# A change to a kernel

A Trainium2 kernel in raw Bass. Each change is traced through the code before it is run; then its result is given, and at the end why.

## The inputs

From the reference program:

~~~python
D_MODEL = 1024
BATCH = 1
SEQ = 1024
DEPTH = 1
DEC_BATCH = 8
DEC_SEQ = 4
PAST_LEN = 512
PAGE_SIZE = 128
HEAD_DIM = 64
MIX_W = D_MODEL
RW_W = MIX_W // 2
ATT_W = MIX_W - RW_W
RW_HEADS = RW_W // HEAD_DIM
ATT_HEADS = ATT_W // HEAD_DIM
IDX_HEADS = 4
IDX_DIM = 64
MAX_TOPK = 256
Q_BLOCK = 128
W_LORA = 64
A_LORA = 64
G_LORA = 128
GN_EPS = 64e-5
LN_EPS = 1e-5
D_FF = 11 * D_MODEL // 4
CONV_W = 3
NUM_BUCKETS = 32
MAX_DISTANCE = 128
DEEPNORM_ALPHA = (2 * DEPTH) ** 0.25
DEEPNORM_BETA = (8 * DEPTH) ** -0.25
SHIFT_COLS = 3 * RW_W + W_LORA + A_LORA + G_LORA
ATT_COLS = 3 * ATT_W + IDX_HEADS * IDX_DIM + IDX_DIM + IDX_HEADS
IN_COLS = SHIFT_COLS + ATT_COLS
kernel_name = 'rwkv7_dsa_hybrid_step'
~~~

The reference program's inputs, by name, type and shape:

~~~text
x_prompt: float32 [1, 1024, 1024]
x_sample: float32 [8, 4, 1024]
cache_k: float32 [1, 40, 128, 8, 64]
cache_v: float32 [1, 40, 128, 8, 64]
cache_kidx: float32 [1, 40, 128, 64]
page_table: int32 [8, 4]
state_wkv: float32 [1, 8, 8, 64, 64]
state_shift: float32 [1, 8, 1, 1792]
state_conv: float32 [1, 8, 2, 2816]
rel_bias: float32 [32, 8]
w_in: float32 [1, 1024, 3652]
shift_mu: float32 [1, 1792]
rw_w0: float32 [1, 512]
rw_w_up: float32 [1, 64, 512]
rw_a0: float32 [1, 512]
rw_a_up: float32 [1, 64, 512]
rw_g_up: float32 [1, 128, 512]
rw_k_k: float32 [1, 512]
rw_k_a: float32 [1, 512]
rw_r_k: float32 [1, 8, 64]
rw_gn_g: float32 [1, 512]
rw_gn_b: float32 [1, 512]
w_out: float32 [1, 1024, 1024]
ln1_g: float32 [1, 1024]
ln1_b: float32 [1, 1024]
ffn_w_up: float32 [1, 1024, 5632]
ffn_conv_w: float32 [1, 3, 2816]
ffn_conv_b: float32 [1, 2816]
ffn_w_down: float32 [1, 2816, 1024]
ln2_g: float32 [1, 1024]
ln2_b: float32 [1, 1024]
~~~

## The kernel

This version passes the check below. Parts that the changes do not touch are left out, as marked.

~~~python
import math
from contextlib import ExitStack
import numpy as np
import concourse.bass as bass
from concourse import mybir
F32 = mybir.dt.float32
F16 = mybir.dt.float16
I32 = mybir.dt.int32
U32 = mybir.dt.uint32
ALU = mybir.AluOpType
ACT = mybir.ActivationFunctionType
AX = mybir.AxisListType
P = 128
DM = 1024
T = 1024
NB, NT = 8, 4
NS = NB * NT
TOK = T + NS
KT = DM // P
D = 64
H = 8
# ... lines 22 to 33 left out
NBUCKET = 32
BIG = 1.0e30
CH3 = TOK // 3
SLAB = 256
XS, WSC = 16.0, 256.0
UN = 1.0 / (XS * WSC)
# ... lines 40 to 45 left out
MX0 = XT0 + KT * TOK
WR0 = MX0 + KT * TOK
NRING, NSTAGE = 4, 2
SW = KT * SLAB
# ... lines 50 to 62 left out
        self.names, self.by, self.nth = {}, [], []
# ... lines 64 to 114 left out
    def token_rows(slab, by, first=1, ahead=None):
# ... lines 116 to 284 left out
def t5_bucket(dist):
# ... lines 286 to 288 left out
    return np.where(n < 16, n, np.minimum(large, NBUCKET - 1))
def constants():
    r = np.arange(P)
# ... lines 292 to 301 left out
    c["sels"] = (r[:, None] // IH == np.arange(NS)[None, :]).astype(f)
    c["hirep"] = np.zeros((P, P), f)
    c["hirep"][:32] = (np.arange(P)[None, :] % 32 == np.arange(32)[:, None])
# ... lines 305 to 310 left out
    c["sum4"] = (r[:, None] % NS == np.arange(NS)[None, :]).astype(f)
# ... lines 312 to 314 left out
for _name, _a in CONSTS.items():
    CONST_AT[_name] = (N_CONST, _a.shape[1])
    N_CONST += _a.shape[1]
N_PAR = 42 + 4 * FT + RWT * NB + FT * NB * 2
def rconstants():
    r = np.arange(P)
    f = np.float32
    j, t = r[:, None] % C, np.arange(C)[None, :]
    before, upto = j < t, j <= t
# ... lines 324 to 328 left out
    c["eye2"] = (r[:, None] % D == np.arange(D)[None, :]).astype(f)
    c["cen"] = (np.eye(P) - (r[:, None] // D == r[None, :] // D) / D).astype(f)
    j, t = r[:, None] % NS, np.arange(NS)[None, :]
# ... lines 332 to 335 left out
    c["bsel"] = (j // NT == np.arange(NB)[None, :]).astype(f)
# ... lines 337 to 339 left out
for _name, _a in RCONSTS.items():
    RCONST_AT[_name] = (N_RCONST, _a.shape[1])
    N_RCONST += _a.shape[1]
def step_kernel(nc, i, o):
    ctx = ExitStack()
    with ctx:
        arena = ctx.enter_context(nc.sbuf_tensor("arena", [P, END], F32))
        banks = [ctx.enter_context(nc.psum_tensor(f"bank{n}", [P, 512], F32)) for n in range(8)]
        def sem(name):
            return ctx.enter_context(nc.semaphore(name))
        def words(at, *shape):
            n = int(np.prod(shape))
            a = arena[:, at:at + n]
            if len(shape) == 2:
                return a.rearrange("p (a b) -> p a b", b=shape[1])
            if len(shape) == 3:
                return a.rearrange("p (a b c) -> p a b c", b=shape[1], c=shape[2])
            if len(shape) == 4:
                return a.rearrange("p (a b c d) -> p a b c d", b=shape[1], c=shape[2], d=shape[3])
            return a
        def halves(at, *shape):
            n = int(np.prod(shape))
            a = arena[:, at:at + n // 2].bitcast(F16)
            if len(shape) == 2:
                return a.rearrange("p (a b) -> p a b", b=shape[1])
            return a
        XH, XL = halves(XT0, KT, TOK), halves(XT0 + KT * TOK // 2, KT, TOK)
        half = KT // 2 * TOK
        MXH = [halves(MX0 + q * half, KT // 2, TOK) for q in range(2)]
        MXL = [halves(MX0 + q * half + half // 2, KT // 2, TOK) for q in range(2)]
        WH = [halves(WR0 + s * SW, KT, SLAB) for s in range(NRING)]
        WL = [halves(WR0 + s * SW + SW // 2, KT, SLAB) for s in range(NRING)]
        STG = [words(WS0 + s * SW, KT * SLAB) for s in range(NSTAGE)]
# ... lines 373 to 376 left out
        def const(*shape):
            at = cursor[0]
            cursor[0] += int(np.prod(shape))
            assert cursor[0] <= G0
            return words(at, *shape)
        CON = const(N_CONST)
        def con(name, *shape):
            at, n = CONST_AT[name]
            a = CON[:, at:at + n]
            if len(shape) == 2:
                return a.rearrange("p (a b) -> p a b", b=shape[1])
# ... lines 388 to 399 left out
        RB = const(2, H)
# ... lines 401 to 410 left out
        RWST = words(IX0 + NIX, 4, CH3)
        SIX = words(IX0 + NIX + 4 * CH3, LS)
        ATS = IX0 + NIX + 4 * CH3 + LS
# ... lines 414 to 417 left out
        QI = words(MX0 + half, 2, TOK)
        KI = words(MX0 + half + 2 * TOK, TOK)
        WIT = words(MX0 + half + 3 * TOK, TOK)
        XF = words(G0, KT, TOK)
        OHT = words(G0 + KT * TOK, 3 * P)
        OHS = words(G0 + KT * TOK + 3 * P, NT, LS)
        RBI = words(G0 + KT * TOK + 3 * P + NT * LS, NT, H * NT)
        RBW = words(G0 + KT * TOK + 3 * P + NT * LS + NT * H * NT, H, P)
        BST = words(IX0, H, 3 * P)
        assert H * 3 * P <= NIX and KT * TOK + 3 * P + NT * LS + NT * H * NT + H * P <= IX0 - G0
        KIP = words(G0 + HP * TOK, NB // 2, PAST)
        QIB = words(G0 + HP * TOK + NB // 2 * PAST, NB // 2, 2 * NT * IH)
        SRL = words(G0 + HP * TOK + NB // 2 * PAST + P, LS)
        PTB = arena[0:1, ATS + 768:ATS + 768 + NB * PG].bitcast(I32)
        PB = words(XT0, 2, 2, T)
        PT = words(XT0 + 4 * T, 2, T)
        MB = words(ATS + 800, 2, 2, 2 * P)
        RSB, RBS, OS = (words(ATS + 800 + 8 * P + 2 * P * k, 2, P) for k in range(3))
        assert ATS + 800 + 14 * P <= END
        MXC = words(ATS, H * TQ, 4)
        NMX = words(ATS + 4 * H * TQ, H * TQ)
        SUM = words(ATS + 5 * H * TQ, H * TQ)
        PARTV = words(ATS, SLAB)
        SKB = [words(WR0 + q * SW, PG, HP, P) for q in range(4)]
        SVB = [words(WR0 + q * SW, PG, H * D) for q in range(4)]
        SP = words(WS0, 2, LS)
        SPT = words(WS0 + 2 * LS, 5, P)
        QBD = words(WS0 + 2 * LS + 5 * P, NB, HP, H * NT)
        AOS = words(WS0 + 2 * LS + 5 * P + NB * HP * H * NT, HP, NS)
# ... lines 447 to 454 stand in the diff
        filled = sem("filled")
        freed = {"act": sem("freed_by_act"), "dve": sem("freed_by_dve")}
        dve_chain, act_chain, pool_chain = sem("dve_chain"), sem("act_chain"), sem("pool_chain")
        tables_ready = sem("tables_ready")
        index_read = sem("index_read")
        kip_in = sem("kip_in")
        kit_out, v_out = sem("kit_out"), sem("v_out")
        pt_in = sem("pt_in")
        qib_ready = sem("qib_ready")
        srl_weighted = sem("srl_weighted")
        bias_out, bias_in = sem("bias_out"), sem("bias_in")
        wis_out, wis_in = sem("wis_out"), sem("wis_in")
        rwst_out = [sem(f"rwst_out{q}") for q in range(4)]
        outs_done = sem("outs_done")
        mask_ready = sem("mask_ready")
        mb_ready, mb_used = sem("mb_ready"), sem("mb_used")
        probs_ready = sem("probs_ready")
        negmax_ready, rsum_ready = sem("negmax_ready"), sem("rsum_ready")
        rsum_spread, heads_hi, heads_lo = sem("rsum_spread"), sem("heads_hi"), sem("heads_lo")
        qbd_ready = sem("qbd_ready")
# ... lines 475 to 513 left out
        def bc(a, n):
            return a.unsqueeze(1).broadcast_to([a.shape[0], n, a.shape[1]])
        def bcl(a, n):
            return a.unsqueeze(2).broadcast_to([a.shape[0], a.shape[1], n])
        def sample_attention_tensor(pe, mm, kind, g):
# ... lines 519 to 543 left out
            def values(g):
# ... lines 545 to 551 left out
                for q in range(4):
                    s = slice(32 * q, 32 * q + 32)
# ... lines 554 to 572 left out
        def sample_attention_scalar(act, kind, g):
# ... lines 574 to 589 left out
            if kind == "sheads":
                b = wait_job(act, ("sat", g))
                for h in range(H):
                    s = slice(D * (h % 2), D * (h % 2) + D)
# ... lines 594 to 596 left out
                if g == 1:
                    emptied(act, ("sat", 1))
                    act.activation(MXH[1][:, :, T:TOK], AOS, ACT.Copy, scale=XS).then_inc(aos_hi, 1)
        def sample_attention_vector(dve, link, kind, g):
# ... lines 601 to 612 left out
            if kind == "sheads" and g == 1:
                dve.wait_ge(aos_hi, 1)
                dve.scalar_tensor_tensor(MXL[1][:, :, T:TOK], AOS, XS, MXH[1][:, :, T:TOK], ALU.mult,
                                         ALU.subtract).then_inc(aos_lo, 1)
        def sample_queries(dve, link):
            dve.wait_ge(slab_lo, SL_OUT)
            link(dve.memset(QBD, 0.0))
            for hp in range(HP):
                for s2 in range(2):
                    s, h = slice(D * s2, D * s2 + D), 2 * hp + s2
# ... lines 623 to 634 left out
        def region(*shape):
            at = cursor[0]
            cursor[0] += int(np.prod(shape))
            return words(at, *shape)
# ... lines 639 to 654 left out
        assert 7680 + HT + HT // 2 <= KT * TOK
        WAUP = words(MX0 + half - 2 * TOK // 2, H * D)
# ... lines 657 to 700 left out
        def rcon(name, *shape):
            at, n = RCONST_AT[name]
            a = RC[:, at:at + n]
            return a.rearrange("p (a b) -> p a b", b=shape[1]) if len(shape) == 2 else a
        MSM, ML, M0T, EYE2 = rcon("msm"), rcon("ml", 5, C), rcon("m0t"), rcon("eye2")
        CEN, ZMSK, ZAM, EYE32, BSEL = (rcon(n) for n in ("cen", "zmsk", "zam", "eye32", "bsel"))
        BOTH = (slice(0, D), slice(D, P))
# ... lines 708 to 770 left out
        def rw_tensor(pe, mm, out_halves):
            low = {"zw": (BOTH[0], 0, WAUP), "za": (BOTH[1], 0, WAUP), "zg": (slice(0, P), 1, GUP)}
# ... lines 773 to 800 left out
            def score_products(i, bp):
                bs = [open_bank(pe, ("sm", i, bp, h)) for h in range(2)]
                for k in range(2):
                    for m in range(2):
                        t = slice(P * (2 * bp + k) + C * m, P * (2 * bp + k) + C * m + C)
# ... lines 806 to 811 left out
            def am(i):
                bs = [open_bank(pe, ("am", i, h)) for h in range(2)]
                for k in range(4):
                    for m in range(2):
                        t = slice(P * k + C * m, P * k + C * m + C)
# ... lines 817 to 944 left out
            def out(_, t):
                out_halves(SL_OUT, range(4, KT), (t,))
            rows_of = lambda h4: slice(NS * h4, NS * h4 + NS)
# ... lines 948 to 1088 left out
        def rw_scalar(act, link, split):
# ... lines 1090 to 1111 left out
            def gate(i):
                c = slice(i // 2, i // 2 + 1)
# ... lines 1114 to 1177 left out
            def fo(i, n):
# ... lines 1179 to 1181 left out
                act.activation(MXH[0][:, i // 2, HT * (i % 2):HT * (i % 2) + HT], NORM[i][4], ACT.Copy, scale=XS).then_inc(fo_hi, 1)
# ... lines 1183 to 1238 left out
            def zfo(_):
                act.wait_ge(zfo_ready, 1)
                act.activation(MXH[0][:, :, T:TOK], ZFO, ACT.Copy, scale=XS).then_inc(zfo_hi, 1)
# ... lines 1242 to 1249 left out
        def rw_vector(dve, link):
# ... lines 1251 to 1289 left out
            def km(i):
                c = slice(i // 2, i // 2 + 1)
# ... lines 1292 to 1327 left out
            def xi(i):
# ... lines 1329 to 1333 left out
                dve.tensor_tensor(x, bc(EYE2, 8), x, ALU.subtract).then_inc(xi_ready, 1)
            def level_update(i, l):
# ... lines 1336 to 1338 left out
                for e in range(2):
# ... lines 1340 to 1342 left out
                    dve.tensor_tensor(own, own, new, ALU.subtract).then_inc(freed["dve"], 1)
# ... lines 1344 to 1378 left out
            def fo(i, n):
                c = slice(i // 2, i // 2 + 1)
# ... lines 1381 to 1389 left out
            def mxl(i):
                t = slice(HT * (i % 2), HT * (i % 2) + HT)
# ... lines 1392 to 1394 left out
                link(dve.scalar_tensor_tensor(MXL[0][:, i // 2, t], NORM[i][4], XS, MXH[0][:, i // 2, t], ALU.mult, ALU.subtract))
# ... lines 1396 to 1398 left out
            def zshift(_):
# ... lines 1400 to 1405 left out
                link(dve.tensor_tensor(ZP, ZP, ZR, ALU.subtract))
# ... lines 1407 to 1413 left out
            def zscan(_):
                dve.wait_ge(zg_ready, 1)
                link(dve.tensor_tensor_scan(flat(ZLL), ZRES, flat(ZA[:, 0:4]), 0.0, ALU.mult, ALU.add))
                dve.tensor_tensor(ZE3, ZLL, ZA[:, 0:4], ALU.subtract).then_inc(zll_ready, 1)
# ... lines 1418 to 1439 left out
            def zsm(_):
# ... lines 1441 to 1446 left out
                dve.tensor_tensor(ZIN, bc(EYE32, 2), ZSM[:, :, 0, :], ALU.subtract).then_inc(zin_ready, 1)
# ... lines 1448 to 1460 left out
            def zy(_):
# ... lines 1462 to 1467 left out
                dve.sem_inc(zy_ready, 1)
# ... lines 1469 to 1483 left out
            def zmxl(_):
                dve.wait_ge(zfo_ready, 1)
                dve.wait_ge(zfo_hi, 1)
                dve.scalar_tensor_tensor(MXL[0][:, :, T:TOK], ZFO, XS, MXH[0][:, :, T:TOK], ALU.mult, ALU.subtract).then_inc(z_done, 1)
# ... lines 1488 to 1524 left out
        PARTO = words(G0 + (TQ + 3) * DM, 2, SLAB)
# ... lines 1526 to 1529 left out
        SIL = words(UP0 + 3 * UPW, UPW)
        HF = words(UP0 + 4 * UPW, 2, TOK)
# ... lines 1532 to 1536 left out
        PARTD = words(UP0 + 3 * DM, 2, SLAB)
        assert (TQ + 3) * DM + 2 * SLAB <= UP0 - G0 and 3 * DM + 2 * SLAB <= END - UP0
# ... lines 1539 to 1553 left out
        def late_sync(sp, load_slab):
# ... lines 1555 to 1558 left out
            sp.dma_start(LN1P.rearrange("p a b -> p (a b)"), i["ln1"].broadcast_to([P, 2 * DM])).then_inc(ln1_in, 16)
# ... lines 1560 to 1576 left out
            sp.dma_start(LN2P.rearrange("p a b -> p (a b)"), i["ln2"].broadcast_to([P, 2 * DM])).then_inc(ln2_in, 16)
# ... lines 1578 to 1583 left out
        def late_tensor(pe, mm, rows, cols, sample_part, sample_sum, token_rows, out_halves):
# ... lines 1585 to 1623 left out
            def down(n, g, t):
# ... lines 1625 to 1629 left out
                out = b[:, SLAB * odd:SLAB * odd + SLAB]
                for k in range(kn):
                    hi, lo = HH[f0 + k][:, P * t:P * t + P], HL[f0 + k][:, P * t:P * t + P]
                    for m, (a, x) in enumerate(((hi, WH[r]), (hi, WL[r]), (lo, WH[r]))):
# ... lines 1634 to 1638 left out
            def down_part(n, g):
# ... lines 1640 to 1642 left out
                for k in range(kn):
                    hi, lo = HH[f0 + k][:, T:TOK], HL[f0 + k][:, T:TOK]
                    for m, (a, x) in enumerate(((hi, WH[r]), (hi, WL[r]), (lo, WH[r]))):
                        i = 3 * (f0 + k) + m
                        s = slice(NS * (i % 4), NS * (i % 4) + NS)
                        last = mm(b[s, 0:SLAB], a, x[:, k, :], i < 4, i >= 3 * FT - 4)
                if g == last_g:
                    last.then_inc(filled, 1)
            def down_sum(n):
                emptied(pe, ("dp", n))
                b = open_bank(pe, ("dn", n, TQ))
                mm(b[0:NS, 0:SLAB], SUM4, PARTD[:, n % 2, :], True, True).then_inc(filled, 1)
            for n in range(3):
                for g, kn in enumerate(DN_G):
                    pe.wait_ge(slab_lo, SL_DN + len(DN_G) * n + g + 1)
# ... lines 1658 to 1664 left out
            pe.wait_ge(slab_lo, NSLAB)
# ... lines 1666 to 1673 left out
        def late_scalar(act, link, split):
            for w in (SL_OUT + 2, SL_OUT + 3, SL_UP, SL_UP + 1):
                split(w)
            for kind, t in ln1_order():
                if kind == "part":
                    continue
                if kind == "up":
                    f, n = t
                    b = wait_job(act, ("col", SL_UP + f, 0, n))
                    act.activation(UPB[:, f % 2, 2 + CH3 * n:2 + CH3 * n + CH3], b[:, 0:CH3], ACT.Copy, scale=UN).then_inc(freed["act"], 1)
# ... lines 1684 to 1689 left out
                for q in range(2):
                    b = wait_job(act, ("t1", t, q))
                    act.activation(XH[:, 4 * q:4 * q + 4, P * t:P * t + tn],
                                   b.rearrange("p (k t) -> p k t", k=4)[:, :, 0:tn], ACT.Copy, scale=XS).then_inc(x1_hi, 1)
            split(SL_UP + 2)
            split(SL_UP + 3)
            for f in range(FT):
# ... lines 1697 to 1701 left out
                for n in range(2 if f < UP_EARLY else 0, 3):
                    b = wait_job(act, ("col", w, 0, n))
                    if n < 2:
                        act.activation(u[:, 2 + CH3 * n:2 + CH3 * n + CH3], b[:, 0:CH3], ACT.Copy,
                                       scale=UN).then_inc(freed["act"], 1)
                    else:
                        act.activation(u[:, 2 + 2 * CH3:2 + T], b[:, 0:T - 2 * CH3], ACT.Copy, scale=UN)
                        act.activation(sampled_up(u, 2, NT), b[:, T - 2 * CH3:CH3].rearrange("p (b t) -> p b t", t=NT),
# ... lines 1710 to 1717 left out
                act.activation(HH[f], HF[:, f % 2, :], ACT.Copy, scale=XS).then_inc(hh_ready, 1)
# ... lines 1719 to 1725 left out
        def layer_norm(dve, link, x, done, par):
            tn = x.shape[0]
# ... lines 1728 to 1731 left out
            link(dve.scalar_tensor_tensor(x, x, LNS[0:tn, 12:13], par[0:tn, 0, :], ALU.subtract, ALU.mult))
# ... lines 1733 to 1735 left out
        def late_vector(dve, link):
            dve.wait_ge(resid_in, 16)
            def residual(n, t):
                tn = P if t < TQ else NS
                b = wait_job(dve, ("row", SL_OUT + n, t))
                x = X1[0:tn, t, SLAB * n:SLAB * n + SLAB]
                dve.scalar_tensor_tensor(x, b[0:tn, 0:SLAB], UN / ALPHA, x, ALU.mult, ALU.add).then_inc(freed["dve"], 1)
            def part(n):
# ... lines 1744 to 1746 left out
                dve.tensor_copy(PARTO[:, n % 2, :], b[:, 0:SLAB]).then_inc(freed["dve"], 1)
# ... lines 1748 to 1755 left out
            for kind, t in ln1_order():
# ... lines 1757 to 1769 left out
                for q in range(2):
                    b = wait_job(dve, ("t1", t, q))
                    dve.wait_ge(x1_hi, 2 * t + q + 1)
                    s = (slice(None), slice(4 * q, 4 * q + 4), slice(P * t, P * t + tn))
                    dve.scalar_tensor_tensor(XL[s], b.rearrange("p (k t) -> p k t", k=4)[:, :, 0:tn], XS, XH[s],
                                             ALU.mult, ALU.subtract).then_inc(freed["dve"], 1)
            link(dve.memset(UPB[:, :, 0:2], 0.0))
            for f in range(FT):
# ... lines 1778 to 1792 left out
                for n in range(3):
                    b = wait_job(dve, ("col", w, 1, n))
                    c0 = CH3 * n
                    cn = CH3 if n < 2 else T - 2 * CH3
                    ins = dve.scalar_tensor_tensor(HF[:, f % 2, c0:c0 + cn], b[:, 0:cn], UN, SIL[:, c0:c0 + cn], ALU.mult, ALU.mult)
                    if n == 2:
                        ins = dve.scalar_tensor_tensor(HF[:, f % 2, T:TOK].rearrange("p (b t) -> p b t", t=NT),
                                                       b[:, cn:CH3].rearrange("p (b t) -> p b t", t=NT), UN,
                                                       sampled_up_shifted(SIL), ALU.mult, ALU.mult)
                    ins.then_inc(freed["dve"], 1)
# ... lines 1803 to 1805 left out
                dve.scalar_tensor_tensor(HL[f], HF[:, f % 2, :], XS, HH[f], ALU.mult, ALU.subtract).then_inc(hl_ready, 1)
            dve.wait_ge(resid_in, 16 * 5)
            dve.wait_ge(ln2_in, 16)
            for n in range(4):
                c = slice(SLAB * n, SLAB * n + SLAB)
# ... lines 1811 to 1813 left out
                dve.tensor_copy(PARTD[:, n % 2, :], b[:, 0:SLAB]).then_inc(freed["dve"], 1)
                for i, t in enumerate((0, TQ, *range(1, TQ // 2)) if n < 3 else DOWN_TILES):
                    b = wait_job(dve, ("dn", n, t))
                    if t == TQ:
                        x, src = Y2S[0:NS, c], b[0:NS, 0:SLAB]
                    elif n < 3:
                        x, src = Y2[:, 2 * t:2 * t + 2, c], b.rearrange("p (t n) -> p t n", t=2)
                    else:
                        x, src = Y2[:, t, c], b[:, 0:SLAB]
# ... lines 1823 to 1846 left out
        def stages_tensor(pe, mm, rows, cols, sample_part, sample_sum, token_rows, qk, transposes, values):
            def out_halves(w, ks, ts):
                r = w % NRING
                if ks[0] == 4:
                    pe.wait_ge(heads_lo, len(UNITS))
                    pe.wait_ge(aos_lo, 1)
                    pe.wait_ge(slab_lo, w + 1)
                for t in ts:
                    tn = P if t < TQ else NS
                    b = open_bank(pe, ("row", w, t)) if ks[0] == 4 else bank(("row", w, t))
                    for k in ks:
                        hi, lo = MXH[k // 4][:, k % 4, P * t:P * t + tn], MXL[k // 4][:, k % 4, P * t:P * t + tn]
                        for m, (a, x) in enumerate(((hi, WH[r]), (hi, WL[r]), (lo, WH[r]))):
                            last = mm(b[0:tn, 0:SLAB], a, x[:, k, :], k == 4 and m == 0, k == 3 and m == 2)
# ... lines 1861 to 1877 left out
        def stages_vector(dve, rw, link):
            for step in rw_order():
                rw(*step)
            dve.sem_inc(mx_ready, 1)
            late_vector(dve, link)
        def stages_gpsimd(pool, split, pages):
            rw = rw_gpsimd(pool, split)
            for step in rw_order():
                rw(*step)
            late_gpsimd(pool, split)
        block = ctx.enter_context(nc.Block())
        IJ = [(j, k0, min(512, P * (j + 1) - k0)) for j, k0 in INDEX_BLOCKS]
        def parts(j):
            w = P * (j + 1)
            near = min(2 * P, w)
            out = [(w - near, near, 0, 0)]
            if w > near:
                first = min(w - near, 2 * P)
                out.append((0, first, 0, 2 * P))
                if w - near > first:
                    out.append((first, w - near - first, 1, 0))
            return out
        @block.sync
        def _(sp):
            def load_slab(w):
                if w >= NSTAGE:
# ... lines 1904 to 1915 stand in the diff
            sp.dma_start(PTB, i["page_table"]).then_inc(pt_in, 16)
            sp.dma_start(OHS[0:NBUCKET], i["ohs"]).then_inc(tables_in, 16)
            load_slab(2)
            emptied(sp, ("bias", H - 1))
            sp.dma_start(biasd, BST.rearrange("p a b -> p (a b)")).then_inc(bias_out, 16)
            sp.wait_ge(bias_out, 16)
            skew = bass.AP(biasd.tensor, biasd.offset + P - 1, [[3 * P * H - 1, P], [3 * P, H], [1, 2 * P]])
            sp.dma_start(BIAS, skew).then_inc(bias_in, 16)
            load_slab(3)
            emptied(sp, ("col", SL_KI, 0, 2))
            sp.dma_start(o["kit"], KI[0:D, :]).then_inc(kit_out, 16)
            for w in range(4, SL_RW + 5):
                if w == SL_RW + 1:
                    emptied(sp, ("row", SL_V + 1, TQ - 1))
                    sp.dma_start(o["v"][0:T].rearrange("(t p) n -> p t n", p=P), VT[:, 0:TQ, :]).then_inc(v_out, 16)
                    sp.dma_start(o["v"][T:TOK], VT[0:NS, TQ, :]).then_inc(v_out, 16)
                load_slab(w)
            rw_n = 0
            for w in range(SL_RW, SL_RW + 7):
                if w + 5 < SL_OUT:
                    load_slab(w + 5)
                for m in range(2):
                    for n in range(3):
                        emptied(sp, ("col", w, m, n))
                        sp.dma_start(prw[2 * (w - SL_RW) + m, :, CH3 * n:CH3 * n + CH3],
# ... lines 1941 to 1958 left out
        def _(pe):
            def mm(out, lhsT, rhs, start, stop):
                return nc.tensor.matmul(out, lhsT, rhs, start=start, stop=stop, skip_group_check=True)
            def bias(h):
                b = open_bank(pe, ("bias", h))
                g = slice(NBUCKET * (h % 4), NBUCKET * (h % 4) + NBUCKET)
                mm(b[:, 0:3 * P], RBW[g, h, :], OHT[g, :], True, True).then_inc(filled, 1)
            def sbias(k):
                k0, kn = ((0, PAST), (PAST, NS))[k]
                b = open_bank(pe, ("sbias", k))
                for q in range(NT):
                    last = mm(b[0:H * NT, 0:kn], RBI[0:NBUCKET, q, :], OHS[0:NBUCKET, q, k0:k0 + kn], q == 0, q == NT - 1)
# ... lines 1971 to 1979 left out
            def cols(w, ms=(0, 1), ns=range(3)):
                pe.wait_ge(slab_lo, w + 1)
                r = w % NRING
                for m in ms:
                    for n in ns:
                        b = open_bank(pe, ("col", w, m, n))
                        last = three(b[:, 0:CH3], [(WH[r][:, k, P * m:P * m + P], WL[r][:, k, P * m:P * m + P],
                                                    XH[:, k, CH3 * n:CH3 * n + CH3], XL[:, k, CH3 * n:CH3 * n + CH3])
                                                   for k in range(KT)], CH3)
                        last.then_inc(filled, 1)
            def rows(w, lo, hi, c0=0, cn=SLAB, ts=range(TQ + 1)):
                pe.wait_ge(slab_lo, w + 1)
                r = w % NRING
                for t in ts:
                    tn = P if t < TQ else NS
                    b = open_bank(pe, ("row", w, t))
                    last = three(b[0:tn, 0:cn], [(hi(k)[:, P * t:P * t + tn], lo(k)[:, P * t:P * t + tn],
                                                  WH[r][:, k, c0:c0 + cn], WL[r][:, k, c0:c0 + cn])
                                                 for k in range(KT)], cn)
                    last.then_inc(filled, 1)
            def sample_part(w, lo, hi):
                pe.wait_ge(slab_lo, w + 1)
                r = w % NRING
                b = open_bank(pe, ("part", w))
                for k in range(KT):
                    h, l = hi(k)[:, T:TOK], lo(k)[:, T:TOK]
                    for m, (a, x) in enumerate(((h, WH[r]), (h, WL[r]), (l, WH[r]))):
                        n = 3 * k + m
                        g = slice(NS * (n % 4), NS * (n % 4) + NS)
                        last = mm(b[g, 0:SLAB], a, x[:, k, :], n < 4, n >= 3 * KT - 4)
                last.then_inc(filled, 1)
            def sample_sum(w, part):
                emptied(pe, ("part", w))
                b = open_bank(pe, ("row", w, TQ))
                mm(b[0:NS, 0:SLAB], SUM4, part, True, True).then_inc(filled, 1)
            def token_rows(w, lo, hi, part, first=1):
                sample_part(w, lo, hi)
                rows(w, lo, hi, ts=(first,))
                sample_sum(w, part)
# ... lines 2019 to 2038 stand in the diff
            first_cols(SL_QI)
            pe.wait_ge(slab_lo, SL_KI + 1)
            for n in range(3):
                b = open_bank(pe, ("col", SL_KI, 0, n))
                kw = lambda a, k: a[SL_KI % NRING][:, k, D:D + P]
                three(b[:, 0:CH3], [(kw(WH, k), kw(WL, k), XH[:, k, CH3 * n:CH3 * n + CH3], XL[:, k, CH3 * n:CH3 * n + CH3])
                                    for k in range(KT)], CH3).then_inc(filled, 1)
            def index_weights():
                b = open_bank(pe, ("wi", 0))
                for t in range(TQ + 1):
                    tn = P if t < TQ else NS
                    last = nc.tensor.transpose(b[0:tn, IH * t:IH * t + IH], WIT[D:D + IH, P * t:P * t + tn], IDN[D:D + IH, D:D + IH])
                last.then_inc(filled, 1)
            pe.wait_ge(consts_in, 32)
            emptied(pe, ("col", SL_KI, 0, 2))
            for n, (j, k0, kn) in enumerate(IJ):
                for h in range(IH):
                    b = open_bank(pe, ("index", j, k0, h))
                    s = slice(D * (h % 2), D * (h % 2) + D)
                    mm(b[:, 0:kn], QI[s, h // 2, P * j:P * j + P], KI[s, k0:k0 + kn], True, True).then_inc(filled, 1)
                    if (n, h) == WI_STEP:
                        index_weights()
                if n == 2:
                    pe.wait_ge(tables_in, 16)
# ... lines 2063 to 2083 left out
            def qk(u):
# ... lines 2085 to 2089 left out
                for n, (k0, kn, q, c) in enumerate(ps):
                    for h in (2 * hp, 2 * hp + 1):
                        s = slice(D * (h % 2), D * (h % 2) + D)
# ... lines 2093 to 2105 left out
            def values(u):
# ... lines 2107 to 2113 left out
                for k in range(j + 1):
                    for h2 in range(2):
                        c = slice(D * (2 * hp + h2), D * (2 * hp + h2) + D)
# ... lines 2117 to 2122 left out
        def _(act):
            chain = [0]
            def link(ins):
                chain[0] += 1
                ins.then_inc(act_chain, 1)
# ... lines 2128 to 2130 left out
                b = wait_job(act, ("sbias", k))
                act.activation(SBIAS[0:H * NT, k0:k0 + kn], b[0:H * NT, 0:kn], ACT.Copy).then_inc(freed["act"], 1)
            def split(w):
                s, r = w % NSTAGE, w % NRING
                act.wait_ge(slab_in[s], 16 * (w // NSTAGE + 1))
                if w >= NRING:
                    slab_free(act, w - NRING)
                act.activation(WH[r].rearrange("p a b -> p (a b)"), STG[s], ACT.Copy, scale=WSC).then_inc(slab_hi, 1)
                act.activation(STG[s], STG[s], ACT.Copy, scale=WSC).then_inc(slab_scaled, 1)
            rw_n = [0]
            def cols(w, dst, ms=(0, 1)):
                for m in ms:
                    for n in range(3):
                        b = wait_job(act, ("col", w, m, n))
                        if dst is None:
                            k = rw_n[0]
                            if k >= 4:
                                act.wait_ge(rwst_out[k % 4], 16 * (k // 4))
                            d = RWST[:, k % 4, :]
                            rw_n[0] += 1
# ... lines 2151 to 2160 stand in the diff
            for n in range(3):
                s = slice(CH3 * n, CH3 * n + CH3)
                b = wait_job(act, ("col", SL_KI, 0, n))
# ... lines 2164 to 2170 stand in the diff
                    b = wait_job(act, ("index", j, k0, h))
                    if n >= 3:
                        act.wait_ge(index_read, n - 2)
                    act.activation(RL[:, n % 3, 0:kn], b[:, 0:kn], ACT.Relu, scale=D ** -0.5).then_inc(freed["act"], 1)
                    n += 1
                    if (nb, h) == WI_STEP:
                        b = wait_job(act, ("wi", 0))
                        act.activation(WI[0:NS, TQ, :], b[0:NS, IH * TQ:IH * (TQ + 1)], ACT.Copy)
                        act.activation(WI[:, 0:TQ, :], b[:, 0:IH * TQ].rearrange("p (t h) -> p t h", h=IH), ACT.Copy).then_inc(freed["act"], 1)
                if nb in BIAS_STEPS:
                    sbias(BIAS_STEPS[nb][1])
            for k, (k0, kn) in enumerate(((0, PAST), (PAST, NS))):
                b = wait_job(act, ("sindex", k))
                act.activation(SRL[:, k0:k0 + kn], b[:, 0:kn], ACT.Relu, scale=D ** -0.5).then_inc(freed["act"], 1)
            for w in (SL_V, SL_V + 1):
                for t in (0, "part", 1, TQ, *range(2, TQ)):
                    if w == SL_V and t == "part":
                        split(3)
                    if w == SL_V and t == 2:
                        split(4)
                    if t == "part":
# ... lines 2192 to 2194 left out
                        act.activation(PARTV, b[:, 0:SLAB], ACT.Copy).then_inc(freed["act"], 1)
# ... lines 2196 to 2198 left out
                    act.activation(VT[0:tn, t, SLAB * (w - SL_V):SLAB * (w - SL_V) + SLAB], b[0:tn, 0:SLAB], ACT.Copy,
# ... lines 2200 to 2215 left out
            for kind, u in att_order():
# ... lines 2217 to 2228 left out
                if kind == "ex":
                    j, hp = UNITS[u]
                    for h2 in range(2):
                        n = 2 * u + h2
                        act.wait_ge(negmax_ready, u + 1)
                        act.activation(PB[:, u % 2, h2, 0:P * (j + 1)], PB[:, u % 2, h2, 0:P * (j + 1)], ACT.Exp, scale=-1.0,
                                       bias=NMX[:, n:n + 1], accum_out=SUM[:, n:n + 1]).then_inc(probs_ready, 1)
                if kind == "av":
                    j, hp = UNITS[u]
                    b = wait_job(act, ("av", j, hp))
                    act.activation(RBS[:, u % 2, :], b[:, P:2 * P], ACT.Copy).then_inc(rsum_spread, 1)
                if kind == "mx":
                    j, hp = UNITS[u]
                    emptied(act, ("av", j, hp))
                    act.activation(MXH[1][:, hp, P * j:P * j + P], OS[:, u % 2, :], ACT.Copy, scale=XS).then_inc(heads_hi, 1)
            stages_scalar(act, rw, link, split)
        @block.vector
        def _(dve):
            chain = [0]
            def link(ins):
# ... lines 2249 to 2265 stand in the diff
            for q in range(NT):
                last = dve.tensor_copy(RBI[0:NBUCKET, q, q:H * NT:NT], RBR[0:NBUCKET, :])
            last.then_inc(tables_ready, 1)
            emptied(dve, ("col", SL_QI, 1, 2))
            link(dve.memset(QIB, 0.0))
            for s2 in range(2):
                for h in range(IH):
                    src = QI[D * (h % 2):D * (h % 2) + D, h // 2, T:TOK].rearrange("p (g s t) -> p g s t", s=2, t=NT)
                    dst = QIB[D * s2:D * s2 + D, :, :].rearrange("p g (s t h) -> p g s t h", s=2, t=NT)
                    dve.tensor_copy(dst[:, :, s2, :, h], src[:, :, s2, :]).then_inc(qib_ready, 1)
            emptied(dve, ("wi", 0))
            dve.wait_ge(bias_out, 16)
            n = 0
            for (j, k0, kn) in IJ:
                for h in range(IH):
                    emptied(dve, ("index", j, k0, h))
                    d = IX[:, off(j) + k0:off(j) + k0 + kn]
                    src, wt = RL[:, n % 3, 0:kn], WI[:, j, h:h + 1]
                    if h == 0:
                        ins = dve.tensor_scalar(d, src, wt, None, ALU.mult)
                    else:
                        ins = dve.scalar_tensor_tensor(d, src, wt, d, ALU.mult, ALU.add)
                    ins.then_inc(index_read, 1)
# ... lines 2289 to 2309 left out
            def select(tiles):
# ... lines 2311 to 2333 left out
                for bit in range(31):
                    link(dve.tensor_tensor(cand_i, cur_i, BITC.bitcast(I32).broadcast_to([P, n]), ALU.bitwise_or))
# ... lines 2336 to 2346 left out
                for k, (a, w, _, _) in enumerate(tiles):
# ... lines 2348 to 2353 left out
                    link(dve.tensor_scalar(a, eq, 1.0, BIG, ALU.subtract, ALU.mult))
                dve.sem_inc(mask_ready, 2)
            JUNK = arena[:, MX0 + half:MX0 + half + off(TQ) // 2].bitcast(mybir.dt.bfloat16)
            RWTMP = words(MX0 + half + 2112, 2 * T)
# ... lines 2358 to 2363 left out
            for kind, u in att_order():
# ... lines 2365 to 2368 left out
                if kind == "lg":
# ... lines 2370 to 2374 left out
                    for qq in range(ps[-1][2] + 1):
                        for h2 in range(2):
                            r = 2 * u + h2
                            b = wait_job(dve, ("lg", j, 2 * hp + h2, qq))
                            for n, (k0, kn, q, c) in enumerate(ps):
                                if q == qq:
                                    m = MB[:, u % 2, h2, 0:kn] if n == 0 else IX[:, off(j) + k0:off(j) + k0 + kn]
                                    ins = dve.tensor_tensor_reduce(
                                        PB[:, u % 2, h2, k0:k0 + kn], b[:, c:c + kn], m, -(D ** -0.5), 3.0e38,
                                        ALU.add, ALU.min, MXC[:, r, n:n + 1])
                            ins.then_inc(freed["dve"], 1)
# ... lines 2386 to 2398 left out
                                b = wait_job(dve, ("pt", j, 2 * hp + h2, q))
                                dve.tensor_copy(PT[:, h2, 512 * q:512 * q + P * len(bs)], b[:, 0:P * len(bs)]).then_inc(freed["dve"], 1)
                if kind == "av":
                    j, hp = UNITS[u]
                    dve.wait_ge(rsum_spread, u + 1)
                    if u >= 2:
                        dve.wait_ge(heads_lo, u - 1)
                    b = wait_job(dve, ("av", j, hp))
                    dve.tensor_tensor(OS[:, u % 2, :], b[:, 0:P], RBS[:, u % 2, :], ALU.mult).then_inc(freed["dve"], 1)
                if kind == "mx":
                    j, hp = UNITS[u]
                    dve.wait_ge(heads_hi, u + 1)
                    dve.scalar_tensor_tensor(MXL[1][:, hp, P * j:P * j + P], OS[:, u % 2, :], XS, MXH[1][:, hp, P * j:P * j + P],
                                             ALU.mult, ALU.subtract).then_inc(heads_lo, 1)
            stages_vector(dve, rw, link)
        @block.gpsimd
        def _(pool):
            pages = lambda b, g: pool.value_load(PTB[0:1, PG * b + g:PG * b + g + 1], min_val=0, max_val=NPOOL - 1)
            def split(w):
                s, r = w % NSTAGE, w % NRING
# ... lines 2419 to 2428 stand in the diff
                        split(2)
                    pool.dma_start(KIP[D * (b % 2):D * (b % 2) + D, b // 2, P * g:P * g + P],
                                   i["kidx"][bass.ds(pages(b, g), 1), :, :].rearrange("a d s -> (a d) s")
                                   ).then_inc(kip_in, 16)
            emptied(pool, ("wi", 0))
            pool.dma_start(wis, WI[0:NS, TQ, :]).then_inc(wis_out, 16)
            pool.wait_ge(wis_out, 16)
            pool.dma_start(WIS, wis.rearrange("s (h a) -> (s h) a", a=1)).then_inc(wis_in, 16)
            for w in range(3, SL_OUT):
                split(w)
            pool.wait_ge(mask_ready, 1)
            pool.wait_ge(bias_in, 16)
            for u, (j, hp) in enumerate(UNITS):
                if u >= 2:
                    jj, hh = UNITS[u - 2]
                    emptied(pool, ("lg", jj, 2 * hh + 1, 0))
                near = min(2, j + 1) * P
                pool.tensor_tensor(MB[:, u % 2, :, 0:near], bc(IX[:, off(j + 1) - near:off(j + 1)], 2),
                                   BIAS[:, 2 * hp:2 * hp + 2, 2 * P - near:2 * P], ALU.add).then_inc(mb_ready, 1)
            stages_gpsimd(pool, split, pages)
def one_hot(dist):
    b = t5_bucket(dist)
    return np.stack([((b == n) & (dist >= 0)) for n in range(NBUCKET)]).astype(np.float32)
def lay_out(v):
# ... lines 2453 to 2455 left out
    slab = lambda m: m.reshape(-1, P, m.shape[1]).transpose(1, 0, 2)
# ... lines 2457 to 2461 left out
    slabs = np.zeros((NSLAB, P, KT, SLAB), np.float32)
# ... lines 2463 to 2467 left out
    for n in range(2):
        for s, c0 in ((SL_V, v0), (SL_Q, q0), (SL_K, k0)):
            slabs[s + n] = slab(w_in[:, c0 + SLAB * n:c0 + SLAB * n + SLAB])
    for n in range(7):
        slabs[SL_RW + n] = slab(w_in[:, SLAB * n:SLAB * n + SLAB])
    for n in range(4):
        slabs[SL_OUT + n] = slab(w["w_out"][0][:, SLAB * n:SLAB * n + SLAB])
    for f in range(FT):
        slabs[SL_UP + f, :, :, 0:P] = slab(up[:, P * f:P * f + P])
        slabs[SL_UP + f, :, :, P:SLAB] = slab(up[:, FF + P * f:FF + P * f + P])
    for n in range(4):
        k = 0
        for g, kn in enumerate(DN_G):
            slabs[SL_DN + len(DN_G) * n + g, :, 0:kn] = slab(down[P * k:P * (k + kn), SLAB * n:SLAB * n + SLAB])
            k += kn
    par = [tiles(w["shift_mu"][0]), tiles(w["rw_w0"][0]), tiles(w["rw_a0"][0]), tiles(w["rw_k_k"][0]), tiles(w["rw_k_a"][0]),
           tiles(w["rw_r_k"][0].reshape(-1)), tiles(w["rw_gn_g"][0]), tiles(w["rw_gn_b"][0])]
    par += [tiles(w["ffn_conv_w"][0][n]) for n in range(3)] + [tiles(w["ffn_conv_b"][0])]
    par.append(w["state_shift"][0, :, 0].T.reshape(RWT, P, NB).transpose(1, 0, 2).reshape(P, -1))
    par.append(w["state_conv"][0].reshape(NB * 2, FT, P).transpose(2, 1, 0).reshape(P, -1))
    r = w["rel_bias"]
# ... lines 2489 to 2496 stand in the diff
        "kcache": w["cache_k"][0].reshape(NPOOL, P, HP, P).transpose(0, 3, 2, 1),
        "rconsts": np.concatenate(list(RCONSTS.values()), 1),
        "w_up": w["rw_w_up"][0], "a_up": w["rw_a_up"][0], "g_up": w["rw_g_up"][0],
        "wkv": w["state_wkv"][0].reshape(NB, HP, 2, 8, 8 * D).transpose(1, 0, 2, 3, 4).reshape(HP, P, 8, D),
        "ln1": np.concatenate([w["ln1_g"][0], w["ln1_b"][0]])[None], "ln2": np.concatenate([w["ln2_g"][0], w["ln2_b"][0]])[None],
        "vcache": w["cache_v"][0].reshape(NPOOL, P, H * D),
    }
OUTS = {"kt": (P, HP, TOK), "kit": (D, TOK), "v": (TOK, H * D), "prw": (RWT, P, TOK), "wkv_p": (HP, P, D), "wkv_s": (HP, P, 8, D),
        "y": (TOK, DM), "conv": (P, FT, 2 * (NB + 1))}
def assemble(got):
    kt = got["kt"].transpose(2, 1, 0).reshape(TOK, H, D)
    v = got["v"].reshape(TOK, H, D)
    ki = got["kit"].T
    last = got["prw"].reshape(SHIFT, TOK)
    cn = got["conv"].reshape(P, FT, NB + 1, 2).transpose(2, 3, 1, 0).reshape(NB + 1, 2, FF)
    out = (got["y"][None, :T], got["y"][T:].reshape(NB, NT, DM),
           kt[:T][None, None], v[:T][None, None], ki[:T][None, None],
           got["wkv_p"].reshape(H, D, D).transpose(0, 2, 1)[None, None],
           last[:, T - 1][None, None, None], cn[:1][None],
           kt[T:].reshape(1, NB, NT, H, D), v[T:].reshape(1, NB, NT, H, D), ki[T:].reshape(1, NB, NT, D),
           got["wkv_s"].reshape(HP, NB, 2, D, D).transpose(1, 0, 2, 3, 4).reshape(1, NB, H, D, D),
           last[:, T + NT - 1::NT].T[None, :, None], cn[1:][None])
    return tuple(np.ascontiguousarray(a) for a in out)
def kernel(**inputs):
# ... lines 2521 to 2524 left out
    ins = {name: nc.dram_tensor(name, a.shape, mybir.dt.from_np(a.dtype), kind="ExternalInput").ap()
           for name, a in arrays.items()}
    outs = {name: nc.dram_tensor(name, shape, F32, kind="ExternalOutput").ap() for name, shape in OUTS.items()}
    step_kernel(nc, ins, outs)
    r = run_bass_kernel_spmd(nc, [arrays], core_ids=[0])
    return assemble({name: r.results[0][name] for name in OUTS})
~~~

## The check

Each version is built for the chip and then run in the instruction-level simulator with its race detector on. The run must end, and the outputs must be finite and agree with the reference within bounds. A version can fail by a data race, a semaphore race, a deadlock, NaN or inf, wrong values, a read of memory that it has not written, or a refusal by the build. The simulator fills memory that was never written with NaN and refuses most reads of bytes that still belong to an earlier tile.

## Change 1, to the kernel above

~~~diff
--- before.py
+++ after.py
@@ -447,8 +447,8 @@
         SST = words(WS0 + 2 * LS + 5 * P + NB * HP * H * NT + HP * NS, 2, 8)
         SAO = words(WS0 + 2 * LS + 5 * P + NB * HP * H * NT + HP * NS + 16, H * D)
         consts_in = sem("consts_in")
-        tables_in, lookup_in = sem("tables_in"), sem("lookup_in")
-        x_in = [sem(f"x_in{q}") for q in range(4)]
+        tables_in, lookup_in, first_low = sem("tables_in"), sem("lookup_in"), sem("first_low")
+        x_in = [sem(f"x_in{k}") for k in range(KT)]
         x_hi, x_lo = sem("x_hi"), sem("x_lo")
         slab_in = [sem(f"slab_in{s}") for s in range(NSTAGE)]
         slab_hi, slab_scaled, slab_lo = sem("slab_hi"), sem("slab_scaled"), sem("slab_lo")
@@ -1904,12 +1904,11 @@
                     sp.wait_ge(slab_hi, w - NSTAGE + 1)
                     sp.wait_ge(slab_lo, w - NSTAGE + 1)
                 sp.dma_start(STG[w % NSTAGE], i["slabs"][w]).then_inc(slab_in[w % NSTAGE], 16)
+            sp.dma_start(RB, i["rb"]).then_inc(lookup_in, 16)
+            sp.dma_start(OHT, i["oht"]).then_inc(lookup_in, 16)
             load_slab(0)
-            for g in range(4):
-                sp.dma_start(RB[NBUCKET * g:NBUCKET * g + NBUCKET], i["rb"]).then_inc(lookup_in, 16)
-                sp.dma_start(OHT[NBUCKET * g:NBUCKET * g + NBUCKET], i["oht"]).then_inc(lookup_in, 16)
-            for q in range(4):
-                sp.dma_start(XF[:, 2 * q:2 * q + 2, :], i["xt"][:, 2 * q:2 * q + 2, :]).then_inc(x_in[q], 16)
+            for k in range(KT):
+                sp.dma_start(XF[:, k, :], i["xt"][:, k, :]).then_inc(x_in[k], 16)
             load_slab(1)
             sp.dma_start(CON, i["consts"]).then_inc(consts_in, 16)
             sp.dma_start(PAR, i["params"]).then_inc(consts_in, 16)
@@ -2019,20 +2018,21 @@
                 rows(w, lo, hi, ts=range(first + 1, TQ))
             xh, xl = (lambda k: XH[:, k, :]), (lambda k: XL[:, k, :])
             def first_cols(w):
-                pe.wait_ge(slab_lo, w + 1)
+                pe.wait_ge(first_low, 1)
                 r = w % NRING
                 bs = [(m, n, open_bank(pe, ("col", w, m, n))) for m in range(2) for n in range(3)]
-                for q in range(4):
-                    pe.wait_ge(x_lo, q + 1)
+                for k in range(KT):
+                    pe.wait_ge(x_lo, k + 1)
+                    if k == KT // 2:
+                        pe.wait_ge(slab_lo, w + 1)
                     for m, n, b in bs:
                         c, s = slice(P * m, P * m + P), slice(CH3 * n, CH3 * n + CH3)
-                        for k in (2 * q, 2 * q + 1):
-                            mm(b[:, 0:CH3], WH[r][:, k, c], XH[:, k, s], k == 0, False)
-                            mm(b[:, 0:CH3], WH[r][:, k, c], XL[:, k, s], False, False)
-                            last = mm(b[:, 0:CH3], WL[r][:, k, c], XH[:, k, s], False, k == KT - 1)
-                        if q == 3:
+                        mm(b[:, 0:CH3], WH[r][:, k, c], XH[:, k, s], k == 0, False)
+                        mm(b[:, 0:CH3], WH[r][:, k, c], XL[:, k, s], False, False)
+                        last = mm(b[:, 0:CH3], WL[r][:, k, c], XH[:, k, s], False, k == KT - 1)
+                        if k == KT - 1:
                             last.then_inc(filled, 1)
-            pe.wait_ge(lookup_in, 16 * 8)
+            pe.wait_ge(lookup_in, 16 * 2)
             pe.wait_ge(tables_ready, 1)
             for h in range(H):
                 bias(h)
@@ -2151,10 +2151,12 @@
                         else:
                             d = dst(m)[:, CH3 * n:CH3 * n + CH3]
                         act.activation(d, b[:, 0:CH3], ACT.Copy, scale=UN).then_inc(freed["act"], 1)
-            split(0)
-            for q in range(4):
-                act.wait_ge(x_in[q], 16)
-                act.activation(XH[:, 2 * q:2 * q + 2, :], XF[:, 2 * q:2 * q + 2, :], ACT.Copy, scale=XS).then_inc(x_hi, 1)
+            act.wait_ge(slab_in[0], 16)
+            act.activation(WH[0].rearrange("p a b -> p (a b)"), STG[0], ACT.Copy, scale=WSC).then_inc(slab_hi, 1)
+            act.sem_inc(slab_scaled, 1)
+            for k in range(KT):
+                act.wait_ge(x_in[k], 16)
+                act.activation(XH[:, k, :], XF[:, k, :], ACT.Copy, scale=XS).then_inc(x_hi, 1)
             split(1)
             cols(SL_QI, lambda m: QI[:, m, :])
             split(2)
@@ -2164,7 +2166,7 @@
                 act.activation(KI[0:D, s], b[0:D, 0:CH3], ACT.Copy, scale=UN)
                 act.activation(KI[D:P, s], b[0:D, 0:CH3], ACT.Copy, scale=UN)
                 act.activation(WIT[D:D + IH, s], b[D:D + IH, 0:CH3], ACT.Copy, scale=UN * IH ** -0.5).then_inc(freed["act"], 1)
-            act.wait_ge(x_lo, 4)
+            act.wait_ge(x_lo, KT)
             n = 0
             for nb, (j, k0, kn) in enumerate(IJ):
                 for h in range(IH):
@@ -2249,17 +2251,25 @@
                 chain[0] += 1
                 ins.then_inc(dve_chain, 1)
                 dve.wait_ge(dve_chain, chain[0])
-            dve.wait_ge(lookup_in, 16 * 8)
+            dve.wait_ge(lookup_in, 16 * 2)
             link(dve.tensor_tensor(RBR, RB[:, 0, :], RB[:, 1, :], ALU.subtract))
             link(dve.tensor_scalar(RBR, RBR, float(D) ** 0.5, None, ALU.mult))
             dve.tensor_copy(RBW, bcl(RBR, P)).then_inc(tables_ready, 1)
             for h in range(H):
                 b = wait_job(dve, ("bias", h))
                 dve.tensor_copy(BST[:, h, :], b[:, 0:3 * P]).then_inc(freed["dve"], 1)
-            for q in range(4):
-                dve.wait_ge(x_hi, q + 1)
-                dve.scalar_tensor_tensor(XL[:, 2 * q:2 * q + 2, :], XF[:, 2 * q:2 * q + 2, :], XS,
-                                         XH[:, 2 * q:2 * q + 2, :], ALU.mult, ALU.subtract).then_inc(x_lo, 1)
+            def first_slab_low(half):
+                c = slice(KT * SLAB // 2 * half, KT * SLAB // 2 * (half + 1))
+                flat_of = lambda a: a.rearrange("p a b -> p (a b)")[:, c]
+                dve.wait_ge(slab_hi, 1)
+                ins = dve.scalar_tensor_tensor(flat_of(WL[0]), STG[0][:, c], WSC, flat_of(WH[0]), ALU.mult, ALU.subtract)
+                ins.then_inc(slab_lo if half else first_low, 1)
+            first_slab_low(0)
+            for k in range(KT):
+                if k == 2:
+                    first_slab_low(1)
+                dve.wait_ge(x_hi, k + 1)
+                dve.scalar_tensor_tensor(XL[:, k, :], XF[:, k, :], XS, XH[:, k, :], ALU.mult, ALU.subtract).then_inc(x_lo, 1)
             dve.wait_ge(consts_in, 32)
             dve.tensor_scalar(OMKA, KAP, -1.0, 1.0, ALU.mult, ALU.add)
             link(dve.memset(RBI[0:NBUCKET], 0.0))
@@ -2419,10 +2429,10 @@
                 pool.wait_ge(slab_scaled, w + 1)
                 pool.tensor_tensor(WL[r].rearrange("p a b -> p (a b)"), STG[s],
                                    WH[r].rearrange("p a b -> p (a b)"), ALU.subtract).then_inc(slab_lo, 1)
-            split(0)
+            pool.wait_ge(slab_lo, 1)
             split(1)
             pool.wait_ge(pt_in, 16)
-            pool.wait_ge(x_lo, 4)
+            pool.wait_ge(x_lo, KT)
             for b in range(NB):
                 for g in range(PG):
                     if PG * b + g == PAGES_AHEAD:
@@ -2489,8 +2499,8 @@
     return {
         "xt": x.T.reshape(KT, P, TOK).transpose(1, 0, 2), "x": x, "slabs": slabs.reshape(NSLAB, P, KT * SLAB),
         "consts": np.concatenate(list(CONSTS.values()), 1), "params": np.concatenate(par, 1),
-        "rb": np.stack([r, np.broadcast_to(r[NBUCKET - 1], r.shape)], 1),
-        "oht": one_hot(2 * P - 1 - np.arange(3 * P)),
+        "rb": np.tile(np.stack([r, np.broadcast_to(r[NBUCKET - 1], r.shape)], 1), (4, 1, 1)),
+        "oht": np.tile(one_hot(2 * P - 1 - np.arange(3 * P)), (4, 1)),
         "ohs": np.stack([one_hot(np.concatenate([PAST + q - np.arange(PAST), q - np.arange(NS) % NT])) for q in range(NT)], 1),
         "page_table": w["page_table"].reshape(1, -1),
         "kidx": w["cache_kidx"][0].transpose(0, 2, 1),
~~~

### Trace

1. The hunks, in order.
   - Semaphores: `first_low` is new, and `x_in` grows from four to `KT` = 8.
   - Sync: RB and OHT become one DMA each, issued before `load_slab(0)`; XF is loaded as eight single-k DMAs.
   - Tensor: `first_cols` waits on `first_low`, walks k singly, and waits on `slab_lo` at k = 4. The lookup wait falls to 32.
   - Scalar: `split(0)` becomes a WH[0] activation plus `act.sem_inc(slab_scaled, 1)`; XH is written in eight pieces.
   - Scalar, index part: the x_lo wait becomes `KT`.
   - Vector: WL[0] is formed in two halves, XL in eight pieces.
   - Pool: `split(0)` becomes `pool.wait_ge(slab_lo, 1)`; the x_lo wait becomes `KT`.
   - Host: `rb` and `oht` are tiled four times.

2. Host shapes. `r` has 32 bucket rows and 8 heads. The stack gives (32, 2, 8), and `np.tile(..., (4, 1, 1))` gives (128, 2, 8). `RB = const(2, H)` is [128, 2, 8]. `one_hot(2 * P - 1 - np.arange(3 * P))` is (32, 384), tiled to (128, 384); OHT is `words(..., 3 * P)`, 384 columns. Row 32g + n receives source row n, exactly what the four removed DMAs of each table wrote. `bias(h)` reads group `NBUCKET * (h % 4)`, so all four groups are still filled.

3. `lookup_in`. Could 32 be reached with one DMA unfinished? Two DMAs each contribute 16, and no other printed line increments it. The Trainium skill's DMA page says that partial counts mean nothing but the full increment means landed data; 32 is the full sum of both. PE and DVE both wait for 32. No bytes are missing.

4. XF loading. `XF[:, k, :]` is [128, 1056], and `x_in[k]` receives one DMA of 16. ACT waits `act.wait_ge(x_in[k], 16)` for k = 0, 4, 7 alike, and writes `XH[:, k, :]`, raising x_hi to k + 1. DVE waits for `x_hi, k + 1`, reads XF and XH, and raises x_lo. The first trip gives 1, the middle trip k = 4 gives 5, the last gives 8. Both waits formerly at 4 are now `KT`, so the full count still guards later reuse of XF's space by KIP and by ACT's index work. A further x_lo wait in the omitted lines cannot be seen.

5. Slab 0 on ACT. STG[0] arrives under `slab_in[0]` = 16. WH[0] is written with scale 256 and slab_hi becomes 1. STG[0] is no longer scaled in place. Who then scales it? DVE's `STG[0][:, c], WSC, flat_of(WH[0]), ALU.mult, ALU.subtract` multiplies by 256 itself. A power of two is exact in fp32, so the low part equals what the pool formed.

6. The bare `act.sem_inc(slab_scaled, 1)`. The Trainium skill's PSUM page warns that a sequencer increment may fire before the earlier engine instruction completes. Does anything take value 1 as proof? The pool's `split(0)` was the waiter for 1 and is gone. `split(1)` on the pool needs 2, and the second increment is attached to the STG[1] scaling activation, behind WH[1] in ACT's strict FIFO. An early first increment therefore cannot release `split(1)` early, and without it every later count would be one short. The line is needed and harmless.

7. `first_slab_low` ranges. KT * SLAB // 2 = 1024. Half 0 covers columns 0..1023, k = 0..3; half 1 covers 1024..2047, k = 4..7. The parameter `half` shadows the outer `half` only inside this function; JUNK and RWTMP still see the outer one. Operands are SBUF fp32 and fp16 with fp16 output, all starting at partition 0, so the different-quadrant hazard does not arise.

8. PE reads. `pe.wait_ge(first_low, 1)` follows DVE's half 0, which itself waited for slab_hi, so WH[0] is whole and WL[0] k = 0..3 written. Trips k = 0..3 read only that. At k = 4, `pe.wait_ge(slab_lo, w + 1)` comes before `WL[r][:, 4, c]`. This needs w = SL_QI = 0; its definition is not printed, but ACT calls `cols(SL_QI, ...)` after `split(1)` and before `split(2)`, with `SL_KI` next, and slab 0 was the first split, which agrees with 0. XL at k is covered by `x_lo, k + 1`.

9. PSUM groups. Six open banks each receive start at k = 0, then three products per k, with stop on the third product at k = 7. Per bank there is one start. The six `filled` increments come at k = 7 in (m, n) order, as the former q = 3 trip gave them, so ACT's job numbering does not shift.

10. slab_lo now has two incrementers. Can the pool's increment for slab 1 satisfy a wait for 1 before DVE finishes? The pool executes `pool.wait_ge(slab_lo, 1)` before `split(1)`, so its first increment always follows DVE's. The value 2 thus means slabs 0 and 1. That line closes the semaphore-race suspicion.

11. Reuse of STG[0]. `load_slab(2)` waits for slab_hi ≥ 1 and slab_lo ≥ 1. slab_lo is raised by half 1. Half 0's read stands earlier on DVE; the skill describes VectorE as strict FIFO, with the next operation starting only after the pipe drains, and two XL operations lie between. ACT's read of STG[0] is covered by slab_hi. The refill cannot overtake either reader. WL[0]'s rewrite for slab 4 is by the pool, which has already observed slab_lo 1, and ACT's `slab_free` gates slab 4 behind PE's use.

12. Deadlock walk. SP issues everything through `load_slab(1)` without waiting. DVE needs lookup_in, then eight bias jobs; PE needs lookup_in and `tables_ready`, which DVE sets first. DVE then needs slab_hi 1, from ACT after `slab_in[0]` alone. At k = 0, 1 DVE needs x_hi 1, 2, and at k == 2 half 1 runs with slab_hi already 1. None of this depends on `first_cols`. The pool starts at slab_lo 1, SP's `load_slab(2)` too. PE's bank opening needs bias jobs freed, which DVE does before half 0. No cycle appears.

13. Semaphore budget. Five more names are created: `first_low` and four x_in. The limit is the 256 on the core, of which some are reserved; the total cannot be formed from the printed lines, and the growth is small. A refusal on this ground is only a residual risk.

14. Weighing. No printed access lacks a producer or an order, and no count disagrees. The riskiest new access is PE's read of the second half of WL[0] in `first_cols`, closed by `if k == KT // 2: pe.wait_ge(slab_lo, w + 1)`; next is the two-engine slab_lo, closed by the pool's wait for 1. The forecast is that the version will pass, with the remaining doubt on unseen waits and the semaphore total.

Verdict before the run: it passes the check (chance of passing: 89 in 100).

### Result

The version passed the check.

## Why change 1 passed

A near version failed with a semaphore race:

~~~text
SemaphoreRace: Pool (I-22202) increments semaphore 118:slab_lo from 1 to 2 and is not ordered after SP (I-70)'s wait for it >= 1, which can be met by DVE (I-18691) (incremented it to 1) and also by this update: on hardware the wait may pass after either.
~~~

From that version to this one:

~~~diff
--- before.py
+++ after.py
@@ -2430,4 +2430,5 @@
                 pool.tensor_tensor(WL[r].rearrange("p a b -> p (a b)"), STG[s],
                                    WH[r].rearrange("p a b -> p (a b)"), ALU.subtract).then_inc(slab_lo, 1)
+            pool.wait_ge(slab_lo, 1)
             split(1)
             pool.wait_ge(pt_in, 16)
~~~

The weak place is `slab_lo`, which now has two incrementing engines. DVE raises it once, through `ins.then_inc(slab_lo if half else first_low, 1)` with half 1; the pool's `split(w)` raises it for later slabs. A wait for 1 must mean that DVE finished slab 0's low part.

`pool.wait_ge(slab_lo, 1)` before `split(1)` keeps that meaning. The pool cannot make its first increment until DVE's has arrived, so 1 stands for slab 0 and 2 for slabs 0 and 1.

The near version lacked only that line. Its message names the pool's increment "from 1 to 2" as not ordered after SP's wait for 1, which either DVE or the pool could meet. That wait is likely SP's `sp.wait_ge(slab_lo, w - NSTAGE + 1)` in `load_slab(2)`, the guard on refilling `STG[0]`. Met by the pool's slab-1 increment, it would no longer show that DVE had read the second half of `STG[0]`. PE's `pe.wait_ge(slab_lo, w + 1)` in `first_cols` rests on the same count; the message does not name it.

The deciding rule fits the message: an increment that a `>=` wait did not count, but that could also meet it in place of a counted one, must be ordered after that wait or after the increments that the wait counted. In the kernel before the change the printed increments of `slab_lo` were the pool's alone, with `split(0)` before `split(1)`.

On a chip. No chip run of this version is shown, and a pass in the simulator leaves that open.

The trace in hindsight. The forecast was right. Step 10 decided it: it asked whether the pool's increment could meet a wait for 1 and closed on `pool.wait_ge(slab_lo, 1)`, the very line the near version lacked. Step 11 followed the refill of `STG[0]` that this guards.

Recounted: `lookup_in` 2 × 16 = 32, halves of 1024 columns, `x_lo` up to 8, five new semaphores; all agree. Step 11 overstated one reason: the VectorE page it rests on adds that a next operation which is not held starts earlier, so the order there rests on the in-order queue and not on the drain.

Step 8 inferred `SL_QI` = 0 from the order of ACT's calls, since its definition is not printed, and step 11 rested on the unprinted `slab_free`. The pass settles the doubt about the semaphore total for the build, and shows no fault from the unseen waits in the simulator.

To carry over. When the first part of a job moves to a second engine that raises the same counting semaphore, and a wait counts that part alone, check that the old engine's first increment is ordered after the new engine's, or after the waits that count the new engine's, so that each count still names one finished piece.
